# A change to a kernel

A Trainium2 kernel in raw Bass. Each change is traced through the code before it is run; then its result is given, and at the end why.

## The inputs

From the reference program:

~~~python
D_MODEL = 1024
BATCH = 1
SEQ = 512
DEPTH = 2
CHUNK = 64
N_MIXERS = 2
EPS = 1e-6
SSD_EXPAND = 2
SSD_D_INNER = SSD_EXPAND * D_MODEL
SSD_HEAD_DIM = 64
SSD_N_HEADS = SSD_D_INNER // SSD_HEAD_DIM
SSD_N_GROUPS = 8
SSD_HEADS_PER_GROUP = SSD_N_HEADS // SSD_N_GROUPS
SSD_D_STATE = 128
SSD_CONV_W = 4
SSD_BC_DIM = SSD_N_GROUPS * SSD_D_STATE
SSD_CONV_DIM = SSD_D_INNER + 2 * SSD_BC_DIM
SSD_IN_DIM = SSD_D_INNER + SSD_CONV_DIM + SSD_N_HEADS
SC_WIDTH = D_MODEL
SC_CONV_W = 3
FFN_HIDDEN = 2816
FFN_CONV_W = 3
N_SSD_LAYERS = (DEPTH + 1) // 2
N_SC_LAYERS = DEPTH // 2
kernel_name = "hybrid_ssd_shortconv_convffn_sandwich"
_drawn_inputs = setup_inputs
def setup_inputs(seed: int = 0) -> dict:
    key = jax.random.key(seed)
    ks = jax.random.split(key, 20)
    f32 = jnp.float32
    nrm = lambda k, shape, s: jax.random.normal(k, shape, f32) * s
    x = jax.random.normal(ks[0], (BATCH, SEQ, D_MODEL), f32)
    gains = lambda k: 1.0 + nrm(k, (DEPTH, D_MODEL), 0.02)
    dt0 = jnp.exp(jax.random.uniform(ks[8], (N_SSD_LAYERS, SSD_N_HEADS), f32,
                                     np.float32(np.log(1e-3)), np.float32(np.log(1e-1))))
    return {
        "x": x,
        "mix_pre_g": gains(ks[1]),
        "mix_post_g": gains(ks[2]),
        "ffn_pre_g": gains(ks[3]),
        "ffn_post_g": gains(ks[4]),
        "ssd_w_in": nrm(ks[5], (N_SSD_LAYERS, D_MODEL, SSD_IN_DIM), D_MODEL ** -0.5),
        "ssd_conv_w": nrm(ks[6], (N_SSD_LAYERS, SSD_CONV_W, SSD_CONV_DIM), SSD_CONV_W ** -0.5),
        "ssd_conv_b": nrm(ks[7], (N_SSD_LAYERS, SSD_CONV_DIM), 0.01),
        "ssd_dt_bias": dt0 + jnp.log(-jnp.expm1(-dt0)),
        "ssd_A_log": jnp.log(jax.random.uniform(ks[9], (N_SSD_LAYERS, SSD_N_HEADS), f32, 1.0, 16.0)),
        "ssd_D": 1.0 + nrm(ks[10], (N_SSD_LAYERS, SSD_N_HEADS), 0.1),
        "ssd_norm_w": 1.0 + nrm(ks[11], (N_SSD_LAYERS, SSD_D_INNER), 0.02),
        "ssd_w_out": nrm(ks[12], (N_SSD_LAYERS, SSD_D_INNER, D_MODEL), SSD_D_INNER ** -0.5),
        "sc_w_in": nrm(ks[13], (N_SC_LAYERS, D_MODEL, 3 * SC_WIDTH), D_MODEL ** -0.5),
        "sc_conv_w": nrm(ks[14], (N_SC_LAYERS, SC_CONV_W, SC_WIDTH), SC_CONV_W ** -0.5),
        "sc_w_out": nrm(ks[15], (N_SC_LAYERS, SC_WIDTH, D_MODEL), SC_WIDTH ** -0.5),
        "ffn_w_up": nrm(ks[16], (DEPTH, D_MODEL, 2 * FFN_HIDDEN), D_MODEL ** -0.5),
        "ffn_conv_w": nrm(ks[17], (DEPTH, FFN_CONV_W, FFN_HIDDEN), FFN_CONV_W ** -0.5),
        "ffn_conv_b": nrm(ks[18], (DEPTH, FFN_HIDDEN), 0.01),
        "ffn_w_down": nrm(ks[19], (DEPTH, FFN_HIDDEN, D_MODEL), FFN_HIDDEN ** -0.5),
    }
def setup_inputs(seed=0):
    import zlib
    import numpy as np
    out = dict(_drawn_inputs(seed))
    spreads = {}
    factors = {'ffn_post_g': 3.155, 'ssd_conv_b': 3.454, 'ffn_conv_b': 6.286}
    for name, (base, spread) in spreads.items():
        noise = np.random.default_rng([zlib.crc32(name.encode()), seed]).standard_normal(out[name].shape)
        drawn = base * np.exp(spread * noise) if base else spread * noise
        out[name] = __import__('jax').numpy.asarray(drawn.astype(out[name].dtype))
    for name, factor in factors.items():
        out[name] = (out[name] * factor).astype(out[name].dtype)
    return out
~~~

## The kernel

This version passes the check below. Parts that the changes do not touch are left out, as marked.

~~~python
from contextlib import ExitStack
import concourse.bass as bass
from concourse import mybir
F32 = mybir.dt.float32
F32R = mybir.dt.float32r
ALU = mybir.AluOpType
ACT = mybir.ActivationFunctionType
P = 128
EPS = 1e-6
KT = 8
def build(nc, x, mix_pre_g, mix_post_g, ffn_pre_g, ffn_post_g, ssd_w_in, ssd_conv_w, ssd_conv_b,
          ssd_dt_bias, ssd_A_log, ssd_D, ssd_norm_w, ssd_w_out, sc_w_in, sc_conv_w, sc_w_out,
          ffn_w_up, ffn_conv_w, ffn_conv_b, ffn_w_down, out):
    _, T, D = x.shape
    C = T // P
    DT = D // P
    DEPTH = mix_pre_g.shape[0]
# ... lines 18 to 28 left out
    W = sc_conv_w.shape[2]
    WT = W // P
    HIDDEN = ffn_conv_b.shape[1]
    FT = HIDDEN // P
    CW = ffn_conv_w.shape[1]
# ... lines 34 to 52 left out
    def col_sc_w(tap, t):
        return 3, CW * FT + tap * WT + t
# ... lines 55 to 76 left out
    SOURCES = []
# ... lines 78 to 83 left out
    U_UP, U_DOWN = [0, 0], [0, 0]
    for layer in range(DEPTH):
        if layer == 1:
            U_SC = len(SOURCES)
            SOURCES += [tall(w_sc, part * W + i * P) for i in range(WT) for part in (1, 2, 0)]
            U_SCO = len(SOURCES)
            SOURCES += [flat(sc_w_out[0], k) for k in range(WT)]
        U_UP[layer] = len(SOURCES)
        SOURCES += [tall(w_up[layer], half * HIDDEN + t * P) for t in range(FT) for half in range(2)]
        U_DOWN[layer] = len(SOURCES)
        SOURCES += [flat(ffn_w_down[layer], k) for k in range(FT)]
    U_END = len(SOURCES)
# ... lines 96 to 102 stand in the diff
        return u + 1 - sum(v <= u for v in FAST)
    def gate_of(n):
        return FAST[2 * n]
    SLOTS = 5
    USE, FREED = {}, []
# ... lines 108 to 111 left out
        elif u in FAST[::2]:
# ... lines 113 to 118 left out
    RAW_PLACE, RAW_COUNT, RAW_FREED = [], [], []
# ... lines 120 to 127 left out
    class Back:
        def __init__(self, nth, unit, groups, banks, tiles, gain, pre):
            self.nth, self.unit, self.groups, self.banks, self.tiles = nth, unit, groups, banks, tiles
            self.gain, self.pre = gain, pre
            self.end = unit + tiles
    LAST = 4
    back = [
        Back(0, U_OUT, [3] + [1] * (IT - 3 - LAST) + [LAST], [(6, 7), (0, 1), (2, 3), (4, 5)], IT, mix_post_g[0], (FFN_PRE, 0)),
        Back(1, U_DOWN[0], [2] + [1] * (FT - 2 - LAST) + [LAST], [(6, 7), (0, 1), (2, 3), (4, 5)], FT, ffn_post_g[0], (MIX_PRE, 1)),
        Back(2, U_SCO, [2] + [1] * (WT - 2 - LAST) + [LAST], [(4, 5), (6, 7), (0, 1), (2, 3)], WT, mix_post_g[1], (FFN_PRE, 1)),
# ... lines 138 to 148 stand in the diff
    HALF_T = T // 2
    RING, FIRST = 10, 2
    AHEAD = 2
    LAG = 3
    acs_dram = nc.dram_tensor("acs_dram", [HEADS, T], F32, kind="Internal").ap()
    ctx = ExitStack()
    with ctx:
        def sb(name, shape, dt=F32, stack=ctx):
            return stack.enter_context(nc.sbuf_tensor(name, shape, dt))
        def sem(name):
            return ctx.enter_context(nc.semaphore(name))
        bank = [ctx.enter_context(nc.psum_tensor(f"bank{n}", [P, 512], F32)) for n in range(8)]
        x_tok = sb("x_tok", [P, C, D])
        h_hi, h_lo = sb("h_hi", [P, DT, T], F32R), sb("h_lo", [P, DT, T], F32R)
# ... lines 163 to 207 left out
        with ExitStack() as rest:
# ... lines 209 to 212 left out
            r_row = sb("r_row", [P, 2, T], stack=rest)
            with ExitStack() as at_boundary:
                scaled = sb("scaled", [P, 2, D], stack=at_boundary)
            cpad = sb("cpad", [P, T + P], stack=rest)
            acc, side = (sb(n, [P, T], stack=rest) for n in ("acc", "side"))
            p1, p7, p6, pu = (sb(n, [P, HALF_T], stack=rest) for n in ("p1", "p7", "p6", "pu"))
            s_two, s_one = sb("s_two", [P, 2, HALF_D], stack=rest), sb("s_one", [P, HALF_D], stack=rest)
            w_raw_b = sb("w_raw_b", [P, 2, D], stack=rest)
            hid = sb("hid", [P, FT, T], stack=rest)
            hs_hi, hs_lo = sb("hs_hi", [P, RING, T], F32R, rest), sb("hs_lo", [P, RING, T], F32R, rest)
        def raw(u):
            return (w_raw if RAW_PLACE[u] < 2 else w_raw_b)[:, RAW_PLACE[u] % 2, :]
        def quarter(h, inner, late):
            return h[:, inner * (KT // 2):(inner + 1) * (KT // 2), late * HALF_T:(late + 1) * HALF_T]
        def tiles(block):
# ... lines 228 to 230 left out
        T_MADE = [5, 6, 8, 3]
# ... lines 232 to 238 left out
        w_hi_done, w_lo_done, unit_done = sem("w_hi_done"), sem("w_lo_done"), sem("unit_done")
        t_made, t_hi_done, t_lo_done = sem("t_made"), sem("t_hi_done"), sem("t_lo_done")
        s_made, prod_done, copied, summed_up = sem("s_made"), sem("prod_done"), sem("copied"), sem("summed_up")
# ... lines 242 to 261 left out
        gate_in, side_in, acc_done, tap_done, act_done, gated_done, hid_hi_done, hid_lo_done = (
            sem(n) for n in ("gate_in", "side_in", "acc_done", "tap_done", "act_done", "gated_done", "hid_hi_done", "hid_lo_done"))
        def one(page_col):
            return par[:, page_col[0], page_col[1]:page_col[1] + 1]
        HID0 = [0, FT, FT + WT]
        GROUP_BANKS = (6, 7, 0, 1, 0, 1)
        block = ctx.enter_context(nc.Block())
        @block.sync
        def _(sp):
            def load(u):
                src, view = SOURCES[u]
                if RAW_FREED[u] is not None:
                    of_pairs, count = RAW_FREED[u]
# ... lines 275 to 341 left out
        def _(act):
            split_at = [1]
            def splits_to(end):
                for u in range(split_at[0], min(end, U_END)):
                    act.wait_ge(raw_landed[RAW_PLACE[u]], RAW_COUNT[u])
                    if u == U_OUT + 3:
                        act.wait_ge(seg_done, GROUPS)
                    elif u == U_OUT + 4:
                        act.wait_ge(scan_done, GROUPS)
                    elif u >= U_OUT + SLOTS:
                        slot_free(u)
                    elif u >= 3:
                        act.wait_ge(unit_done, u - 2)
                    nc.scalar.activation(w_hi[slot(u)][:], raw(u), ACT.Copy).then_inc(w_hi_done, 1)
                    split_at[0] = u + 1
# ... lines 357 to 500 left out
            def boundary(b, first):
# ... lines 502 to 526 left out
                nc.scalar.activation(q_up[:, b.nth, :], x_sums[:, b.nth, :], ACT.Copy, bias=EPS * EPS, scale=EPS / D).then_inc(q_done, 1)
                splits_to(b.end + AHEAD + 2)
                act.wait_ge(row_mm, b.nth + 1)
                nc.scalar.copy(r_row[:, 0, :], bank[b.banks[3][0]][:]).then_inc(row_done, 1)
            def gate_conv(layer, t):
                n = HID0[2 * layer] + t
                act.wait_ge(gate_in, n + 1)
                if n:
                    act.wait_ge(gated_done, n)
                nc.scalar.activation(acc[:], cpad[:, CW - 1:CW - 1 + T], ACT.Identity, bias=one(col_ffn_b(layer, t)),
                                     scale=one(col_ffn_w(layer, CW - 1, t))).then_inc(acc_done, 1)
# ... lines 538 to 631 stand in the diff
            nc.scalar.activation(unread[:, 1:2], eps[:], ACT.Sqrt)
            boundary(back[0], True)
# ... lines 634 to 641 stand in the diff
            boundary(back[3], False)
        @block.vector
        def _(dve):
            split_at = [1]
            def splits_to(end):
                for u in range(split_at[0], min(end, U_END)):
                    dve.wait_ge(w_hi_done, nth(u))
                    nc.vector.tensor_tensor(w_lo[slot(u)][:], raw(u), w_hi[slot(u)][:].bitcast(F32),
                                            ALU.subtract).then_inc(w_lo_done, 1)
                    split_at[0] = u + 1
# ... lines 652 to 830 left out
            def taps(n, cols):
                dve.wait_ge(acc_done, n + 1)
                for tap in range(CW - 1):
                    if tap:
                        dve.wait_ge(tap_done, 2 * n + tap)
                    nc.vector.scalar_tensor_tensor(out=acc[:], in0=cpad[:, tap:tap + T], scalar=one(cols(tap)), in1=acc[:],
                                                   op0=ALU.mult, op1=ALU.add).then_inc(tap_done, 1)
# ... lines 838 to 884 stand in the diff
                nc.vector.tensor_tensor(side[:, HALF_T:], pu[:], p7[:], ALU.add).then_inc(summed_up, 1)
# ... lines 886 to 893 stand in the diff
                elif part == 1:
                    dve.wait_ge(t_made, at + 2)
                    nc.vector.tensor_tensor(b11, b12, b11, ALU.subtract).then_inc(t_made, 1)
                    whole(b22, 1, 1)
                elif part == 2:
                    dve.wait_ge(t_made, at + 4)
                    nc.vector.tensor_tensor(b12, b22, b12, ALU.subtract).then_inc(t_made, 1)
                    dve.wait_ge(t_made, at + 5)
                    nc.vector.tensor_tensor(b22, b22, b11, ALU.subtract).then_inc(t_made, 1)
                else:
# ... lines 904 to 911 stand in the diff
                dve.wait_ge(raw_landed[RAW_PLACE[u]], RAW_COUNT[u])
                dve.wait_ge(raw_landed[RAW_PLACE[u + 1]], RAW_COUNT[u + 1])
                if n:
                    dve.wait_ge(s1_lo_done, n)
                    dve.wait_ge(ss_lo_done, n)
                nc.vector.tensor_tensor(s_one[:], a21, a22, ALU.add).then_inc(s_made, 1)
                nc.vector.tensor_tensor(s3, a11, a21, ALU.subtract).then_inc(s_made, 1)
                dve.wait_ge(s_made, 4 * n + 1)
                nc.vector.tensor_tensor(s2, s_one[:], a11, ALU.subtract).then_inc(s_made, 1)
                dve.wait_ge(s_made, 4 * n + 3)
                nc.vector.tensor_tensor(a21, a12, s2, ALU.subtract).then_inc(s_made, 1)
            def gate_row(layer, t):
                u, n = U_UP[layer] + 2 * t, HID0[2 * layer] + t
                dve.wait_ge(unit_done, nth(u))
                if n:
                    dve.wait_ge(tap_done, 2 * n)
                nc.vector.tensor_tensor(cpad[:, CW - 1:CW - 1 + T], bank[UP_BANKS[layer][2 * (t % 2)]][:], r_row[:, 0, :],
                                        ALU.mult).then_inc(gate_in, 1)
            def gate_single(layer, t):
                dve.wait_ge(unit_done, nth(U_UP[layer] + 2 * t + 1))
# ... lines 932 to 1025 stand in the diff
            boundary(back[0])
            clear_pad(2)
            ffn_up(0)
            boundary(back[1])
# ... lines 1030 to 1037 stand in the diff
            boundary(back[3])
        @block.tensor
        def _(pe):
            def three(dst, wh, wl, xh, xl, start, stop, **more):
                nc.tensor.matmul(dst, wh, xh, start=start, stop=False, **more)
# ... lines 1043 to 1047 left out
            def unit(u, dst, behind={}):
                pe.wait_ge(w_lo_done, nth(u))
                hi, lo = w_hi[slot(u)], w_lo[slot(u)]
                for k in range(KT):
                    cols = slice(k * P, (k + 1) * P)
                    last = three(dst, hi[:, cols], lo[:, cols], h_hi[:, k, :], h_lo[:, k, :], k == 0, k == KT - 1)
                    if k in behind:
                        behind[k]()
                last.then_inc(unit_done, 1)
# ... lines 1057 to 1077 left out
            def project(b, in_hi, in_lo, landed, free, between={}):
                k0 = 0
                for n, size in enumerate(b.groups):
                    final = n == len(b.groups) - 1
                    for c in range(C):
                        if n == 0 and c in free:
                            free[c]()
                        for half in range(2):
                            dst = bank[b.banks[c][half]]
# ... lines 1087 to 1089 left out
                            for k in range(k0, k0 + size):
# ... lines 1091 to 1096 left out
                                x_hi, x_lo = in_hi[:, k % in_hi.shape[1], toks], in_lo[:, k % in_lo.shape[1], toks]
# ... lines 1098 to 1245 left out
                last.then_inc(y_sum_mm, 1)
            def q_taken():
                pe.wait_ge(q_done, 1)
            def y_out():
# ... lines 1250 to 1290 stand in the diff
                enter(b, banks)
                def single(t, half):
                    if t >= 2:
                        pe.wait_ge(gated_done if half else gate_in, HID0[2 * layer] + t - 1)
                    unit(U_UP[layer] + 2 * t + half, bank[banks[2 * (t % 2) + half]][:])
                for t in range(AHEAD // 2, PLAIN):
# ... lines 1297 to 1303 stand in the diff
            def hid_landed(first):
                def wait(k):
                    pe.wait_ge(hid_lo_done, first + k + 1)
# ... lines 1307 to 1339 stand in the diff
        "ssd_A_log", "ssd_D", "ssd_norm_w", "ssd_w_out", "sc_w_in", "sc_conv_w", "sc_w_out", "ffn_w_up", "ffn_conv_w",
        "ffn_conv_b", "ffn_w_down"]
def kernel(**inputs):
    import numpy as np
# ... lines 1344 to 1355 left out
~~~

## The check

Each version is built for the chip and then run in the instruction-level simulator with its race detector on. The run must end, and the outputs must be finite and agree with the reference within bounds. A version can fail by a data race, a semaphore race, a deadlock, NaN or inf, wrong values, a read of memory that it has not written, or a refusal by the build. The simulator fills memory that was never written with NaN and refuses most reads of bytes that still belong to an earlier tile. The race detector takes semaphore waits and drains, with what follows from them, as order. Queue order serves between TensorE's matmuls and transposes, except in the row-tile case below; on another engine it does not order a compute instruction's write after an earlier compute instruction's read, whatever the distance. It also counts as data races, when nothing orders them, two engines on one PSUM bank and 32-partition quadrant, reads included; two matmuls from different row tiles of one tiling mode into one bank and quadrant; and two Pool instructions in which different Q7 cores both read or both write the same 16 partitions, the cores being counted from each operand's start partition. A wait on an engine's compute instruction covers its earlier compute instructions. Most reads of SBUF or PSUM bytes last written under another tensor's name are refused, padding included.

## Change 1, to the kernel above

~~~diff
--- before.py
+++ after.py
@@ -96,7 +96,12 @@
     GU = 6
     PLAIN = 5
     FP = (FT - PLAIN + 1) // 2
-    FAST = [U_UP[layer] + 2 * (PLAIN + 2 * i) + half for layer in range(DEPTH) for i in range(FP) for half in range(2)]
+    SC_PAIRS = (3, 5, 7)
+    PAIRS = [FP, len(SC_PAIRS), FP]
+    PAIR0 = [0, FP, FP + len(SC_PAIRS)]
+    FAST = [U_UP[0] + 2 * (PLAIN + 2 * i) + half for i in range(FP) for half in range(2)]
+    FAST += [U_SC + 3 * i + half for i in SC_PAIRS for half in range(2)]
+    FAST += [U_UP[1] + 2 * (PLAIN + 2 * i) + half for i in range(FP) for half in range(2)]
     PRODUCTS = 7
     READ = {"A11 A12": 2, "S3 S2": 4, "S4 A22": 6, "S1": 7}
     def nth(u):
@@ -138,11 +143,13 @@
         Back(3, U_DOWN[1], [2] + [1] * (FT - 2 - LAST) + [LAST], [(4, 5), (6, 7), (0, 1), (2, 3)], FT, ffn_post_g[1], None),
     ]
     UP_BANKS = [(6, 7, 0, 1), (4, 5, 6, 7)]
-    SC_BANKS = (6, 7, 0, 1, 2, 3)
-    PAIR_BANKS = [(0, 2, 3, 4, 5), (6, 0, 1, 2, 3)]
+    SC_BANKS = (6, 7, 0)
+    def sc_bank(i, part):
+        return 1 + part if i == 1 else SC_BANKS[part]
+    PAIR_BANKS = [(0, 2, 3, 4, 5), (1, 2, 3, 4, 5), (6, 0, 1, 2, 3)]
     AT_P1, AT_P2, AT_P7, AT_P3, AT_P5 = range(5)
-    def pair_bank(layer, which):
-        return PAIR_BANKS[layer][which]
+    def pair_bank(stage, which):
+        return PAIR_BANKS[stage][which]
     SUM_C11, SUM_C21, SUM_U, SUM_C12, SUM_C22 = range(1, 6)
     COPY_P1, COPY_P7, COPY_P6 = range(1, 4)
     SUMS, COPIES = 5, 3
@@ -538,94 +545,133 @@
             def gate_silu(layer, t):
                 act.wait_ge(tap_done, 2 * (HID0[2 * layer] + t) + 2)
                 nc.scalar.activation(acc[:], acc[:], ACT.Silu).then_inc(act_done, 1)
-            def aa_high(layer, i):
-                n, u = FP * layer + i, gate_of(FP * layer + i)
+            def aa_high(stage, i):
+                n, u = PAIR0[stage] + i, gate_of(PAIR0[stage] + i)
                 act.wait_ge(raw_landed[RAW_PLACE[u]], RAW_COUNT[u])
                 slot_free((n, "A11 A12"))
                 nc.scalar.activation(w_hi[slot((n, "A11 A12"))][:], raw(u), ACT.Copy).then_inc(aa_hi_done, 1)
-            def ss_high(layer, i):
-                n = FP * layer + i
+            def ss_high(stage, i):
+                n = PAIR0[stage] + i
                 act.wait_ge(s_made, 4 * n + 3)
                 slot_free((n, "S3 S2"))
                 nc.scalar.activation(w_hi[slot((n, "S3 S2"))][:], s_two[:].rearrange("p a n -> p (a n)"), ACT.Copy).then_inc(ss_hi_done, 1)
-            def sa_high(layer, i):
-                n, u = FP * layer + i, gate_of(FP * layer + i)
+            def sa_high(stage, i):
+                n, u = PAIR0[stage] + i, gate_of(PAIR0[stage] + i)
                 act.wait_ge(s_made, 4 * n + 4)
                 slot_free((n, "S4 A22"))
                 nc.scalar.activation(w_hi[slot((n, "S4 A22"))][:], raw(u + 1), ACT.Copy).then_inc(sa_hi_done, 1)
-            def s1_high(layer, i):
-                n = FP * layer + i
+            def s1_high(stage, i):
+                n = PAIR0[stage] + i
                 act.wait_ge(s_made, 4 * n + 1)
                 slot_free((n, "S1"))
                 nc.scalar.activation(w_hi[slot((n, "S1"))][:, 0:HALF_D], s_one[:], ACT.Copy).then_inc(s1_hi_done, 1)
-            def t_high(layer, k):
-                act.wait_ge(t_made, 8 * layer + T_MADE[k])
+            def t_high(stage, k):
+                act.wait_ge(t_made, 8 * stage + T_MADE[k])
                 nc.scalar.activation(t_part(hs_hi, k), tiles(T_RAW[k]), ACT.Copy).then_inc(t_hi_done, 1)
             hid_at = [0]
-            def hid_high(layer, end):
-                for k in range(hid_at[0], min(end, FT)):
-                    act.wait_ge(gated_done, HID0[2 * layer] + k + 1)
+            def hid_high(stage, end):
+                for k in range(hid_at[0], min(end, back[stage].tiles)):
+                    act.wait_ge(gated_done, HID0[stage] + k + 1)
                     if k >= RING:
-                        act.wait_ge(unit_done, nth(U_DOWN[layer] + k - RING))
+                        act.wait_ge(unit_done, nth(back[stage].unit + k - RING))
                     elif k >= FIRST:
-                        act.wait_ge(prod_done, PRODUCTS * FP * (layer + 1))
+                        act.wait_ge(prod_done, PRODUCTS * (PAIR0[stage] + PAIRS[stage]))
                     nc.scalar.activation(hs_hi[:, k % RING, :], hid[:, k, :], ACT.Copy).then_inc(hid_hi_done, 1)
                     hid_at[0] = k + 1
             def ffn_up(layer):
                 for t in range(PLAIN):
-                    u, end = U_UP[layer] + 2 * t, gate_of(FP * layer)
+                    u, end = U_UP[layer] + 2 * t, gate_of(PAIR0[2 * layer])
                     splits_to(min(u + 4, end))
                     if t in (2, 3):
-                        t_high(layer, 2 * (t - 2))
-                        t_high(layer, 2 * (t - 2) + 1)
+                        t_high(2 * layer, 2 * (t - 2))
+                        t_high(2 * layer, 2 * (t - 2) + 1)
                     elif t == 4:
-                        aa_high(layer, 0)
-                        ss_high(layer, 0)
-                        sa_high(layer, 0)
+                        aa_high(2 * layer, 0)
+                        ss_high(2 * layer, 0)
+                        sa_high(2 * layer, 0)
                     gate_conv(layer, t)
                     splits_to(min(u + 5, end))
                     if t == PLAIN - 1:
-                        s1_high(layer, 0)
+                        s1_high(2 * layer, 0)
                     gate_silu(layer, t)
                 hid_at[0] = 0
                 for i in range(FP):
-                    n, t, more = FP * layer + i, PLAIN + 2 * i, i + 1 < FP
+                    n, t, more = PAIR0[2 * layer] + i, PLAIN + 2 * i, i + 1 < FP
                     single = gate_of(n) + 2
                     split_at[0] = single
-                    act.wait_ge(prod_done, PRODUCTS * n + 1)
-                    if n:
-                        act.wait_ge(summed_up, SUMS * n)
-                    nc.scalar.copy(p1[:], bank[pair_bank(layer, AT_P1)][:, 0:HALF_T]).then_inc(copied, 1)
-                    splits_to(single + 1)
-                    act.wait_ge(prod_done, PRODUCTS * n + 3)
-                    nc.scalar.copy(p7[:], bank[pair_bank(layer, AT_P7)][:, 0:HALF_T]).then_inc(copied, 1)
-                    splits_to(single + 2)
-                    act.wait_ge(prod_done, PRODUCTS * n + 4)
-                    nc.scalar.copy(p6[:], bank[pair_bank(layer, AT_P1)][:, 0:HALF_T]).then_inc(copied, 1)
+                    copies(2 * layer, i, single + 1)
                     if more:
-                        aa_high(layer, i + 1)
-                        ss_high(layer, i + 1)
-                        sa_high(layer, i + 1)
+                        aa_high(2 * layer, i + 1)
+                        ss_high(2 * layer, i + 1)
+                        sa_high(2 * layer, i + 1)
                     else:
-                        hid_high(layer, FIRST)
+                        hid_high(2 * layer, FIRST)
                         splits_to(single + 3)
                     gate_conv(layer, t)
                     gate_silu(layer, t)
                     if more:
-                        s1_high(layer, i + 1)
+                        s1_high(2 * layer, i + 1)
                         gate_conv(layer, t + 1)
                         gate_silu(layer, t + 1)
                 for k in range(2, FT):
                     splits_to(U_DOWN[layer] + k + 1)
-                    hid_high(layer, k + 2)
-            def sc_in(i):
-                u, n = U_SC + 3 * i, HID0[1] + i
-                splits_to(u + 4)
+                    hid_high(2 * layer, k + 2)
+            def sc_conv(i):
+                n = HID0[1] + i
                 act.wait_ge(gate_in, n + 1)
+                act.wait_ge(gated_done, n)
                 nc.scalar.activation(acc[:], cpad[:, CW - 1:CW - 1 + T], ACT.Copy, scale=one(col_sc_w(CW - 1, i))).then_inc(acc_done, 1)
-                splits_to(u + 6)
-                act.wait_ge(gated_done, n + 1)
-                nc.scalar.activation(hs_hi[:, i, :], hid[:, i, :], ACT.Copy).then_inc(hid_hi_done, 1)
+            def copies(stage, i, behind):
+                n = PAIR0[stage] + i
+                act.wait_ge(prod_done, PRODUCTS * n + 1)
+                if n:
+                    act.wait_ge(summed_up, SUMS * n)
+                nc.scalar.copy(p1[:], bank[pair_bank(stage, AT_P1)][:, 0:HALF_T]).then_inc(copied, 1)
+                splits_to(behind)
+                act.wait_ge(prod_done, PRODUCTS * n + 3)
+                nc.scalar.copy(p7[:], bank[pair_bank(stage, AT_P7)][:, 0:HALF_T]).then_inc(copied, 1)
+                splits_to(behind + 1)
+                act.wait_ge(prod_done, PRODUCTS * n + 4)
+                nc.scalar.copy(p6[:], bank[pair_bank(stage, AT_P1)][:, 0:HALF_T]).then_inc(copied, 1)
+            def sc_up():
+                end = gate_of(PAIR0[1])
+                for i in range(SC_PAIRS[0]):
+                    u = U_SC + 3 * i
+                    splits_to(min(u + 4, end))
+                    if i == 2:
+                        aa_high(1, 0)
+                        ss_high(1, 0)
+                        sa_high(1, 0)
+                        s1_high(1, 0)
+                    sc_conv(i)
+                    if i == 1:
+                        t_high(1, 0)
+                    splits_to(min(u + 6, end))
+                    if i == 1:
+                        t_high(1, 1)
+                        t_high(1, 2)
+                        t_high(1, 3)
+                hid_at[0] = 0
+                for j, i in enumerate(SC_PAIRS):
+                    last = gate_of(PAIR0[1] + j) + 2
+                    split_at[0] = last
+                    splits_to(last + 1)
+                    copies(1, j, last + 2)
+                    if j + 1 < PAIRS[1]:
+                        splits_to(last + 4)
+                        aa_high(1, j + 1)
+                        sc_conv(i)
+                        ss_high(1, j + 1)
+                        sa_high(1, j + 1)
+                        s1_high(1, j + 1)
+                        sc_conv(i + 1)
+                    else:
+                        hid_high(1, FIRST)
+                        splits_to(last + 4)
+                        sc_conv(i)
+                for k in range(2, WT):
+                    splits_to(U_SCO + k + 1)
+                    hid_high(1, k + 2)
             splits_to(U_OUT + SLOTS)
             act.wait_ge(y_sum_mm, 1)
             nc.scalar.activation(q_tok[:], bank[5][:, 0:C], ACT.Copy, bias=EPS * EPS, scale=EPS / INNER).then_inc(q_done, 1)
@@ -634,8 +680,7 @@
             ffn_up(0)
             nc.scalar.activation(unread[:, 2:3], eps[:], ACT.Sqrt)
             boundary(back[1], False)
-            for i in range(WT):
-                sc_in(i)
+            sc_up()
             boundary(back[2], False)
             ffn_up(1)
             nc.scalar.activation(unread[:, 2:3], eps[:], ACT.Sqrt)
@@ -838,47 +883,47 @@
             def low_hidden(n, at, tile):
                 dve.wait_ge(hid_hi_done, n + 1)
                 nc.vector.tensor_tensor(hs_lo[:, at, :], tile, hs_hi[:, at, :].bitcast(F32), ALU.subtract).then_inc(hid_lo_done, 1)
-            sides, hid_at = [0], [0]
-            def hid_low(layer, end):
-                for k in range(hid_at[0], min(end, FT)):
-                    low_hidden(HID0[2 * layer] + k, k % RING, hid[:, k, :])
+            hid_at = [0]
+            def hid_low(stage, end):
+                for k in range(hid_at[0], min(end, back[stage].tiles)):
+                    low_hidden(HID0[stage] + k, k % RING, hid[:, k, :])
                     hid_at[0] = k + 1
             def gate_taps(layer, t):
                 taps(HID0[2 * layer] + t, lambda tap: col_ffn_w(layer, tap, t))
-            def aa_low(layer, i):
-                n, u = FP * layer + i, gate_of(FP * layer + i)
+            def aa_low(stage, i):
+                n, u = PAIR0[stage] + i, gate_of(PAIR0[stage] + i)
                 at = slot((n, "A11 A12"))
                 dve.wait_ge(aa_hi_done, n + 1)
                 nc.vector.tensor_tensor(w_lo[at][:], raw(u), w_hi[at][:].bitcast(F32), ALU.subtract).then_inc(aa_lo_done, 1)
-            def ss_low(layer, i):
-                n = FP * layer + i
+            def ss_low(stage, i):
+                n = PAIR0[stage] + i
                 at = slot((n, "S3 S2"))
                 dve.wait_ge(ss_hi_done, n + 1)
                 nc.vector.tensor_tensor(w_lo[at][:], s_two[:].rearrange("p a n -> p (a n)"), w_hi[at][:].bitcast(F32),
                                         ALU.subtract).then_inc(ss_lo_done, 1)
-            def sa_low(layer, i):
-                n, u = FP * layer + i, gate_of(FP * layer + i)
+            def sa_low(stage, i):
+                n, u = PAIR0[stage] + i, gate_of(PAIR0[stage] + i)
                 at = slot((n, "S4 A22"))
                 dve.wait_ge(sa_hi_done, n + 1)
                 nc.vector.tensor_tensor(w_lo[at][:], raw(u + 1), w_hi[at][:].bitcast(F32), ALU.subtract).then_inc(sa_lo_done, 1)
-            def s1_low(layer, i):
-                n = FP * layer + i
+            def s1_low(stage, i):
+                n = PAIR0[stage] + i
                 at, cols = slot((n, "S1")), slice(0, HALF_D)
                 dve.wait_ge(s1_hi_done, n + 1)
                 nc.vector.tensor_tensor(w_lo[at][:, cols], s_one[:], w_hi[at][:, cols].bitcast(F32),
                                         ALU.subtract).then_inc(s1_lo_done, 1)
-            def t_low(layer, k):
-                dve.wait_ge(t_hi_done, 4 * layer + k + 1)
+            def t_low(stage, k):
+                dve.wait_ge(t_hi_done, 4 * stage + k + 1)
                 nc.vector.tensor_tensor(t_part(hs_lo, k), tiles(T_RAW[k]), t_part(hs_hi, k).bitcast(F32),
                                         ALU.subtract).then_inc(t_lo_done, 1)
             early, late = (cpad[:, CW - 1 + n * HALF_T:CW - 1 + (n + 1) * HALF_T] for n in range(2))
             def last_sums(layer, i):
-                n = FP * layer + i
+                n = PAIR0[2 * layer] + i
                 dve.wait_ge(copied, COPIES * n + COPY_P6)
                 dve.wait_ge(prod_done, PRODUCTS * (n + 1))
-                nc.vector.tensor_tensor(pu[:], p6[:], bank[pair_bank(layer, AT_P5)][:, 0:HALF_T], ALU.add).then_inc(summed_up, 1)
+                nc.vector.tensor_tensor(pu[:], p6[:], bank[pair_bank(2 * layer, AT_P5)][:, 0:HALF_T], ALU.add).then_inc(summed_up, 1)
                 dve.wait_ge(summed_up, SUMS * n + SUM_U)
-                nc.vector.tensor_tensor(late, pu[:], bank[pair_bank(layer, AT_P3)][:, 0:HALF_T], ALU.add).then_inc(summed_up, 1)
+                nc.vector.tensor_tensor(late, pu[:], bank[pair_bank(2 * layer, AT_P3)][:, 0:HALF_T], ALU.add).then_inc(summed_up, 1)
                 dve.wait_ge(summed_up, SUMS * n + SUM_C12)
                 whole = cpad[:, CW - 1:CW - 1 + T]
                 nc.vector.tensor_tensor(whole, whole, r_row[:, 0, :], ALU.mult).then_inc(gate_in, 1)
@@ -886,8 +931,8 @@
             def whole(dst, inner, late):
                 nc.vector.tensor_tensor(tiles(dst), quarter(h_hi, inner, late).bitcast(F32), quarter(h_lo, inner, late).bitcast(F32),
                                         ALU.add).then_inc(t_made, 1)
-            def block_sums(layer, part):
-                at = 8 * layer
+            def block_sums(stage, part):
+                at = 8 * stage
                 if part == 0:
                     whole(b11, 0, 0)
                     whole(b12, 0, 1)
@@ -904,8 +949,8 @@
                     whole(b21, 1, 0)
                     dve.wait_ge(t_made, at + 7)
                     nc.vector.tensor_tensor(b21, b21, b22, ALU.subtract).then_inc(t_made, 1)
-            def weight_sums(layer, i):
-                n, u = FP * layer + i, gate_of(FP * layer + i)
+            def weight_sums(stage, i):
+                n, u = PAIR0[stage] + i, gate_of(PAIR0[stage] + i)
                 a11, a12 = raw(u)[:, 0:HALF_D], raw(u)[:, HALF_D:]
                 a21, a22 = raw(u + 1)[:, 0:HALF_D], raw(u + 1)[:, HALF_D:]
                 s3, s2 = s_two[:, 0, :], s_two[:, 1, :]
@@ -932,94 +977,168 @@
                 dve.wait_ge(act_done, FT * layer + t + 1)
                 nc.vector.tensor_tensor(hid[:, t, :], bank[UP_BANKS[layer][2 * (t % 2) + 1]][:], acc[:], ALU.mult).then_inc(gated_done, 1)
             def gate_pair(layer, t):
-                n = FP * layer + (t - PLAIN) // 2
+                n = PAIR0[2 * layer] + (t - PLAIN) // 2
                 dve.wait_ge(summed_up, SUMS * (n + 1))
                 dve.wait_ge(act_done, FT * layer + t + 1)
-                dve.wait_ge(t_lo_done, 4 * (layer + 1))
+                dve.wait_ge(t_lo_done, 4 * (2 * layer + 1))
                 nc.vector.tensor_tensor(hid[:, t, :], side[:], acc[:], ALU.mult).then_inc(gated_done, 1)
             def ffn_up(layer):
                 for t in range(PLAIN):
-                    u, end = U_UP[layer] + 2 * t, gate_of(FP * layer)
+                    u, end = U_UP[layer] + 2 * t, gate_of(PAIR0[2 * layer])
                     gate_row(layer, t)
                     splits_to(min(u + 4, end))
                     if t == 1:
-                        block_sums(layer, 1)
+                        block_sums(2 * layer, 1)
                     elif t == 2:
-                        block_sums(layer, 3)
+                        block_sums(2 * layer, 3)
                     elif t == 3:
-                        t_low(layer, 1)
-                        t_low(layer, 2)
+                        t_low(2 * layer, 1)
+                        t_low(2 * layer, 2)
                     elif t == 4:
-                        aa_low(layer, 0)
+                        aa_low(2 * layer, 0)
                     gate_taps(layer, t)
                     splits_to(min(u + 5, end))
                     if t < 2:
-                        block_sums(layer, 2 * t)
+                        block_sums(2 * layer, 2 * t)
                     elif t == 2:
-                        t_low(layer, 0)
+                        t_low(2 * layer, 0)
                     elif t == 3:
-                        weight_sums(layer, 0)
+                        weight_sums(2 * layer, 0)
                     elif t == 4:
-                        ss_low(layer, 0)
+                        ss_low(2 * layer, 0)
                     gate_single(layer, t)
-                sa_low(layer, 0)
-                t_low(layer, 3)
-                s1_low(layer, 0)
+                sa_low(2 * layer, 0)
+                t_low(2 * layer, 3)
+                s1_low(2 * layer, 0)
                 hid_at[0] = 0
                 for i in range(FP):
-                    n, t, more = FP * layer + i, PLAIN + 2 * i, i + 1 < FP
+                    n, t, more = PAIR0[2 * layer] + i, PLAIN + 2 * i, i + 1 < FP
                     single = gate_of(n) + 2
                     split_at[0] = single
                     splits_to(single + 1)
                     dve.wait_ge(copied, COPIES * n + COPY_P1)
                     dve.wait_ge(prod_done, PRODUCTS * n + 2)
                     dve.wait_ge(tap_done, 2 * (HID0[2 * layer] + t))
-                    nc.vector.tensor_tensor(early, p1[:], bank[pair_bank(layer, AT_P2)][:, 0:HALF_T], ALU.add).then_inc(summed_up, 1)
+                    nc.vector.tensor_tensor(early, p1[:], bank[pair_bank(2 * layer, AT_P2)][:, 0:HALF_T], ALU.add).then_inc(summed_up, 1)
                     splits_to(single + 2)
                     if more:
-                        weight_sums(layer, i + 1)
-                        aa_low(layer, i + 1)
+                        weight_sums(2 * layer, i + 1)
+                        aa_low(2 * layer, i + 1)
                     else:
-                        hid_low(layer, FIRST)
+                        hid_low(2 * layer, FIRST)
                         splits_to(single + 3)
                     dve.wait_ge(copied, COPIES * n + COPY_P6)
                     dve.wait_ge(prod_done, PRODUCTS * n + 6)
                     if i:
                         dve.wait_ge(gated_done, HID0[2 * layer] + t - 1)
-                    nc.vector.tensor_tensor(side[:, 0:HALF_T], p6[:], bank[pair_bank(layer, AT_P7)][:, 0:HALF_T],
+                    nc.vector.tensor_tensor(side[:, 0:HALF_T], p6[:], bank[pair_bank(2 * layer, AT_P7)][:, 0:HALF_T],
                                             ALU.add).then_inc(summed_up, 1)
                     last_sums(layer, i)
                     if more:
-                        ss_low(layer, i + 1)
+                        ss_low(2 * layer, i + 1)
                     gate_taps(layer, t)
                     if more:
-                        sa_low(layer, i + 1)
+                        sa_low(2 * layer, i + 1)
                     gate_pair(layer, t)
                     if more:
                         gate_row(layer, t + 1)
-                        s1_low(layer, i + 1)
+                        s1_low(2 * layer, i + 1)
                         gate_taps(layer, t + 1)
                         gate_single(layer, t + 1)
                 for k in range(2, FT):
                     splits_to(U_DOWN[layer] + k + 1)
-                    hid_low(layer, k + 2)
-            def sc_in(i):
-                u, n = U_SC + 3 * i, HID0[1] + i
-                banks = [SC_BANKS[3 * (i % 2) + part] for part in range(3)]
-                dve.wait_ge(unit_done, nth(u))
-                nc.vector.tensor_tensor(side[:], bank[banks[0]][:], r_row[:, 1, :], ALU.mult).then_inc(side_in, 1)
-                sides[0] += 1
-                splits_to(u + 4)
-                dve.wait_ge(side_in, sides[0])
-                dve.wait_ge(unit_done, nth(u + 1))
-                nc.vector.tensor_tensor(cpad[:, CW - 1:CW - 1 + T], side[:], bank[banks[1]][:], ALU.mult).then_inc(gate_in, 1)
-                splits_to(u + 5)
-                taps(n, lambda tap: col_sc_w(tap, i))
-                dve.wait_ge(unit_done, nth(u + 2))
-                dve.wait_ge(tap_done, 2 * n + 2)
-                nc.vector.tensor_tensor(hid[:, i, :], bank[banks[2]][:], acc[:], ALU.mult).then_inc(gated_done, 1)
-                splits_to(u + 6)
-                low_hidden(n, i, hid[:, i, :])
+                    hid_low(2 * layer, k + 2)
+            def sc_scaled(i):
+                dve.wait_ge(unit_done, nth(U_SC + 3 * i))
+                nc.vector.tensor_tensor(side[:], bank[sc_bank(i, 0)][:], r_row[:, 1, :], ALU.mult).then_inc(side_in, 1)
+            def sc_product(i):
+                dve.wait_ge(side_in, i + 1)
+                dve.wait_ge(unit_done, nth(U_SC + 3 * i + 1))
+                nc.vector.tensor_tensor(cpad[:, CW - 1:CW - 1 + T], side[:], bank[sc_bank(i, 1)][:], ALU.mult).then_inc(gate_in, 1)
+            def sc_taps(i):
+                taps(HID0[1] + i, lambda tap: col_sc_w(tap, i))
+            def sc_gated(i):
+                dve.wait_ge(unit_done, nth(U_SC + 3 * i + 2))
+                dve.wait_ge(tap_done, 2 * (HID0[1] + i) + 2)
+                nc.vector.tensor_tensor(hid[:, i, :], bank[sc_bank(i, 2)][:], acc[:], ALU.mult).then_inc(gated_done, 1)
+            def sc_pair_product(j, i):
+                n = PAIR0[1] + j
+                whole = cpad[:, CW - 1:CW - 1 + T]
+                dve.wait_ge(prod_done, PRODUCTS * (n + 1))
+                nc.vector.tensor_tensor(pu[:], p6[:], bank[pair_bank(1, AT_P5)][:, 0:HALF_T], ALU.add).then_inc(summed_up, 1)
+                dve.wait_ge(summed_up, SUMS * n + SUM_U)
+                nc.vector.tensor_tensor(late, pu[:], bank[pair_bank(1, AT_P3)][:, 0:HALF_T], ALU.add).then_inc(summed_up, 1)
+                dve.wait_ge(summed_up, SUMS * n + SUM_C12)
+                nc.vector.tensor_tensor(whole, whole, r_row[:, 1, :], ALU.mult).then_inc(side_in, 1)
+                nc.vector.tensor_tensor(side[:, HALF_T:], pu[:], p7[:], ALU.add).then_inc(summed_up, 1)
+                dve.wait_ge(side_in, i + 1)
+                dve.wait_ge(summed_up, SUMS * n + SUM_C22)
+                nc.vector.tensor_tensor(whole, whole, side[:], ALU.mult).then_inc(gate_in, 1)
+            def sc_up():
+                end = gate_of(PAIR0[1])
+                for i in range(SC_PAIRS[0]):
+                    u = U_SC + 3 * i
+                    sc_scaled(i)
+                    splits_to(min(u + 4, end))
+                    if i < 2:
+                        block_sums(1, 2 * i)
+                    else:
+                        weight_sums(1, 0)
+                        aa_low(1, 0)
+                    sc_product(i)
+                    if i < 2:
+                        block_sums(1, 2 * i + 1)
+                    else:
+                        t_low(1, 0)
+                        ss_low(1, 0)
+                    splits_to(min(u + 5, end))
+                    sc_taps(i)
+                    if i == 2:
+                        t_low(1, 1)
+                    sc_gated(i)
+                    splits_to(min(u + 6, end))
+                sa_low(1, 0)
+                t_low(1, 2)
+                s1_low(1, 0)
+                t_low(1, 3)
+                hid_at[0] = 0
+                for j, i in enumerate(SC_PAIRS):
+                    n, more = PAIR0[1] + j, j + 1 < PAIRS[1]
+                    last = gate_of(n) + 2
+                    split_at[0] = last
+                    splits_to(last + 1)
+                    dve.wait_ge(copied, COPIES * n + COPY_P1)
+                    dve.wait_ge(prod_done, PRODUCTS * n + 2)
+                    dve.wait_ge(tap_done, 2 * (HID0[1] + i))
+                    nc.vector.tensor_tensor(early, p1[:], bank[pair_bank(1, AT_P2)][:, 0:HALF_T], ALU.add).then_inc(summed_up, 1)
+                    splits_to(last + 3)
+                    if more:
+                        weight_sums(1, j + 1)
+                    else:
+                        hid_low(1, FIRST)
+                    dve.wait_ge(copied, COPIES * n + COPY_P6)
+                    dve.wait_ge(prod_done, PRODUCTS * n + 6)
+                    dve.wait_ge(gated_done, HID0[1] + i)
+                    dve.wait_ge(t_lo_done, 8)
+                    nc.vector.tensor_tensor(side[:, 0:HALF_T], p6[:], bank[pair_bank(1, AT_P7)][:, 0:HALF_T],
+                                            ALU.add).then_inc(summed_up, 1)
+                    splits_to(last + 4)
+                    sc_pair_product(j, i)
+                    if more:
+                        aa_low(1, j + 1)
+                    sc_taps(i)
+                    sc_gated(i)
+                    if more:
+                        ss_low(1, j + 1)
+                        sc_scaled(i + 1)
+                        sa_low(1, j + 1)
+                        sc_product(i + 1)
+                        s1_low(1, j + 1)
+                        sc_taps(i + 1)
+                        sc_gated(i + 1)
+                for k in range(2, WT):
+                    splits_to(U_SCO + k + 1)
+                    hid_low(1, k + 2)
             def clear_pad(n):
                 nc.vector.memset(cpad[:, 0:CW - 1], 0.0).then_inc(pads_done, 1)
                 dve.wait_ge(pads_done, n)
@@ -1030,8 +1149,7 @@
             clear_pad(3)
             nc.vector.tensor_tensor(r_row[:, 1, :], r_row[:, 0, :], r_row[:, 0, :], ALU.mult).then_inc(row2_done, 1)
             dve.wait_ge(row2_done, 1)
-            for i in range(WT):
-                sc_in(i)
+            sc_up()
             boundary(back[2])
             clear_pad(4)
             ffn_up(1)
@@ -1250,41 +1368,45 @@
                 y_taken()
                 sum_y()
             project(back[0], y_hi, y_lo, y_landed, {1: z_taken, 2: y_taken}, {(3, 0): y_out, (3, 1): q_taken})
-            def block(layer, i, part, late, which, x_hi, x_lo, start, stop):
-                n = FP * layer + i
+            def block(stage, i, part, late, which, x_hi, x_lo, start, stop):
+                n = PAIR0[stage] + i
                 at = slot((n, part))
-                dst = bank[pair_bank(layer, which)][:, 0:HALF_T]
+                dst = bank[pair_bank(stage, which)][:, 0:HALF_T]
                 for k in range(KT // 2):
                     cols = slice(late * HALF_D + k * P, late * HALF_D + (k + 1) * P)
                     last = three(dst, w_hi[at][:, cols], w_lo[at][:, cols], x_hi[:, k, :], x_lo[:, k, :],
                                  start and k == 0, stop and k == KT // 2 - 1, skip_group_check=not start)
                 last.then_inc(prod_done, 1)
-            def up_pair(layer, i):
-                n = FP * layer + i
+            def by_blocks(stage, i):
+                n = PAIR0[stage] + i
                 t_hi, t_lo = ([t_part(hs, k) for k in range(4)] for hs in (hs_hi, hs_lo))
                 pe.wait_ge(aa_lo_done, n + 1)
                 if n:
                     pe.wait_ge(summed_up, SUMS * n)
-                if i == 0:
-                    pe.wait_ge(gated_done, HID0[2 * layer] + PLAIN - 1)
-                block(layer, i, "A11 A12", 0, AT_P1, quarter(h_hi, 0, 0), quarter(h_lo, 0, 0), True, True)
-                block(layer, i, "A11 A12", 1, AT_P2, quarter(h_hi, 1, 0), quarter(h_lo, 1, 0), True, True)
+                if i == 0 and stage == 1:
+                    pe.wait_ge(side_in, 2)
+                    pe.wait_ge(gate_in, HID0[stage] + 2)
+                    pe.wait_ge(gated_done, HID0[stage] + 2)
+                elif i == 0:
+                    pe.wait_ge(gated_done, HID0[stage] + PLAIN - 1)
+                block(stage, i, "A11 A12", 0, AT_P1, quarter(h_hi, 0, 0), quarter(h_lo, 0, 0), True, True)
+                block(stage, i, "A11 A12", 1, AT_P2, quarter(h_hi, 1, 0), quarter(h_lo, 1, 0), True, True)
                 pe.wait_ge(ss_lo_done, n + 1)
                 if i == 0:
-                    pe.wait_ge(t_lo_done, 4 * layer + 2)
-                block(layer, i, "S3 S2", 0, AT_P7, t_hi[0], t_lo[0], True, True)
+                    pe.wait_ge(t_lo_done, 4 * stage + 2)
+                block(stage, i, "S3 S2", 0, AT_P7, t_hi[0], t_lo[0], True, True)
                 pe.wait_ge(copied, COPIES * n + COPY_P1)
-                block(layer, i, "S3 S2", 1, AT_P1, t_hi[1], t_lo[1], False, True)
+                block(stage, i, "S3 S2", 1, AT_P1, t_hi[1], t_lo[1], False, True)
                 pe.wait_ge(sa_lo_done, n + 1)
-                block(layer, i, "S4 A22", 0, AT_P3, quarter(h_hi, 1, 1), quarter(h_lo, 1, 1), True, True)
+                block(stage, i, "S4 A22", 0, AT_P3, quarter(h_hi, 1, 1), quarter(h_lo, 1, 1), True, True)
                 pe.wait_ge(copied, COPIES * n + COPY_P7)
                 if i == 0:
-                    pe.wait_ge(t_lo_done, 4 * layer + 3)
-                block(layer, i, "S4 A22", 1, AT_P7, t_hi[2], t_lo[2], False, True)
+                    pe.wait_ge(t_lo_done, 4 * stage + 3)
+                block(stage, i, "S4 A22", 1, AT_P7, t_hi[2], t_lo[2], False, True)
                 pe.wait_ge(s1_lo_done, n + 1)
                 if i == 0:
-                    pe.wait_ge(t_lo_done, 4 * layer + 4)
-                block(layer, i, "S1", 0, AT_P5, t_hi[3], t_lo[3], True, True)
+                    pe.wait_ge(t_lo_done, 4 * stage + 4)
+                block(stage, i, "S1", 0, AT_P5, t_hi[3], t_lo[3], True, True)
             def up(layer):
                 b = back[2 * layer]
                 banks = UP_BANKS[layer]
@@ -1297,7 +1419,7 @@
                     single(t, 0)
                     single(t, 1)
                 for i in range(FP):
-                    up_pair(layer, i)
+                    by_blocks(2 * layer, i)
                     if i + 1 < FP:
                         single(PLAIN + 2 * i + 1, 0)
                         single(PLAIN + 2 * i + 1, 1)
@@ -1307,33 +1429,39 @@
                 return wait
             def hid_taken(layer, count):
                 def wait():
-                    pe.wait_ge(copied, COPIES * FP * (layer + 1))
+                    pe.wait_ge(copied, COPIES * (PAIR0[2 * layer] + FP))
                     pe.wait_ge(gated_done, HID0[2 * layer] + FT - 1)
-                    pe.wait_ge(summed_up, SUMS * (FP * (layer + 1) - 1) + count)
+                    pe.wait_ge(summed_up, SUMS * (PAIR0[2 * layer] + FP - 1) + count)
                 return wait
             def pairs_taken(layer):
                 return {0: hid_taken(layer, 0), 2: hid_taken(layer, SUM_C21), 3: hid_taken(layer, SUM_C12)}
             up(0)
             project(back[1], hs_hi, hs_lo, hid_landed(HID0[0]), pairs_taken(0))
             enter(back[1], SC_BANKS)
-            for n in range(AHEAD, 3 * WT):
-                i, part = n // 3, n % 3
-                if i >= 2:
-                    if part == 0:
-                        pe.wait_ge(side_in, i - 1)
-                    elif part == 1:
-                        pe.wait_ge(gate_in, HID0[1] + i - 1)
-                    else:
-                        pe.wait_ge(gated_done, HID0[1] + i - 1)
-                unit(U_SC + n, bank[SC_BANKS[n % 6]][:])
-            def sc_taken(gated):
-                def wait():
-                    pe.wait_ge(side_in, WT if gated else WT - 1)
-                    pe.wait_ge(gate_in, HID0[1] + WT - 1)
-                    if gated:
-                        pe.wait_ge(gated_done, HID0[1] + gated)
-                return wait
-            project(back[2], hs_hi, hs_lo, hid_landed(HID0[1]), {1: sc_taken(0), 2: sc_taken(WT - 1), 3: sc_taken(WT)})
+            for i in range(WT):
+                for part in range(3):
+                    if 3 * i + part < AHEAD or i in SC_PAIRS and part == 1:
+                        continue
+                    if i in SC_PAIRS and part == 0:
+                        by_blocks(1, SC_PAIRS.index(i))
+                        continue
+                    if i >= 2:
+                        if part == 0:
+                            pe.wait_ge(side_in, i - 1)
+                        elif part == 1:
+                            pe.wait_ge(gate_in, HID0[1] + i - 1)
+                        else:
+                            pe.wait_ge(gated_done, HID0[1] + (i if i > 2 else 1))
+                    unit(U_SC + 3 * i + part, bank[sc_bank(i, part)][:])
+            def sums_taken():
+                pe.wait_ge(summed_up, SUMS * (PAIR0[1] + PAIRS[1]))
+            def parts_taken():
+                pe.wait_ge(side_in, WT - 1)
+                pe.wait_ge(gate_in, HID0[1] + WT - 1)
+            def all_taken():
+                pe.wait_ge(copied, COPIES * (PAIR0[1] + PAIRS[1]))
+                pe.wait_ge(gated_done, HID0[1] + WT)
+            project(back[2], hs_hi, hs_lo, hid_landed(HID0[1]), {0: sums_taken, 1: parts_taken, 2: all_taken})
             up(1)
             project(back[3], hs_hi, hs_lo, hid_landed(HID0[2]), pairs_taken(1))
 _INS = ["x", "mix_pre_g", "mix_post_g", "ffn_pre_g", "ffn_post_g", "ssd_w_in", "ssd_conv_w", "ssd_conv_b", "ssd_dt_bias",
~~~

### Trace

1. The diff in order.
- Constants: `SC_PAIRS = (3, 5, 7)`, `PAIRS`, `PAIR0`; `FAST` gains six shortconv units. This moves `nth`, `gate_of`, and the slot plan.
- Banks: `SC_BANKS` shrinks to (6, 7, 0), `sc_bank` is new, and `PAIR_BANKS` gets a middle row (1, 2, 3, 4, 5).
- ScalarE: the helpers take `stage` in place of `layer`. `hid_high` now takes its limit and unit from `back[stage]`. `copies` is factored out, and `sc_up` replaces `sc_in`.
- VectorE: the same renaming, `hid_low` limited by `back[stage].tiles`, new `sc_scaled`, `sc_product`, `sc_pair_product` and `sc_up`.
- TensorE: `block` and `by_blocks` are staged, the shortconv loop is rewritten, and new waits go to `project(back[2], ...)`.

2. Numbers. FT = 2816/128 = 22, WT = 1024/128 = 8, and FP = (22 − 5 + 1)//2 = 9. So `PAIRS` = [9, 3, 9], `PAIR0` = [0, 9, 12], and `HID0` = [0, 22, 30]. `FAST` holds 18 + 6 + 18 units, and `gate_of(n)` = `FAST[2n]` agrees: gate_of(9) is U_SC + 9, gate_of(12) is U_UP[1] + 10. The old form `FP * layer + i` would have put layer 1 at 9; it is 12 now, and every printed use goes through `PAIR0`. Whether the left-out `slot` and `FREED` lines derive their pairs from `FAST` alone is not printed; the visible `elif u in FAST[::2]` does.

3. Stage 0 up to the pairs. `ffn_up(0)` passes `2 * layer` = 0. `t_high` waits `8 * 0 + T_MADE[k]`, `by_blocks(0, i)` waits `t_lo_done` at 2, 3, 4, and `gate_pair` waits `4 * (2 * layer + 1)` = 4. These are the old numbers. `copies(0, i, single + 1)` issues copy p1, `splits_to(single + 1)`, p7, `splits_to(single + 2)`, p6, the same sequence as the removed lines. `copies` is defined below `ffn_up` in the same function, but the call happens later, so the name is bound by then.

4. Which entry is `back[stage]`? The list is `Back(0, U_OUT, ..., IT, ...)`, `Back(1, U_DOWN[0], ..., FT, ...)`, `Back(2, U_SCO, ..., WT, ...)`, `Back(3, U_DOWN[1], ..., FT, ...)`. Stages run 0 for the first FFN, 1 for the shortconv, 2 for the second FFN. The projection that consumes stage 0's `hid` is `project(back[1], hs_hi, hs_lo, hid_landed(HID0[0]), ...)`. So stage s is consumed by `back[s + 1]`, whereas `hid_high` reads `back[stage].tiles` and `back[stage].unit`. For stage 0 that is the SSD output projection: tiles = IT, unit = U_OUT. IT's own line is left out, but ssd_w_out has 2048 rows, and the tile count over it is 16.

5. `hid_high(0, end)` by hand. `hid_high(0, FIRST)` makes k = 0 and 1. Then `for k in range(2, FT)` calls `hid_high(2 * layer, k + 2)`: k = 2 makes tiles 2 and 3, k = 3 makes 4, and k = 14 makes 15. At k = 15 the call has end 17, but `range(hid_at[0], min(17, 16))` is range(16, 16) and is empty. The calls to k = 21 are empty too. `hid_hi_done` ends stage 0 at 16, not 22. `hid_low` has the same limit, so `hid_lo_done` ends at 16.

6. Could a race come before that? For k ≥ `RING` = 10, the wait is `unit_done` at `nth(back[0].unit + k - RING)` = nth(U_OUT + 0) for k = 10, long satisfied. The write of `hs_hi[:, 0, :]` then has no direct wait on the projection's read for U_DOWN[0] + 0. Tile m = k + 1 is, however, written after `splits_to(U_DOWN[0] + m)`, whose last split is unit U_DOWN[0] + m − 1. That split calls `slot_free(u)` over five slots, so if the left-out body waits for the unit five uses back, U_DOWN[0] + m − 6 is done. For m = 10 this is unit 4, past unit 0. Earlier waits of the ACT queue hold for its later instructions, so the overwrite is ordered under that reading. `hs_lo` on VectorE is written after `hid_hi_done`, which carries the same order. A race here is therefore not shown.

7. TensorE's side. `hid_landed(first)` waits `hid_lo_done` at `first + k + 1`. For `back[1]` the groups are [2], sixteen of 1, then [4], so k runs 0 to 21. The call of the landed callback lies in left-out lines, but its argument is the tile index. At k = 16 the wait is for 17, with 16 the most reached from stage 0.

8. Can later increments raise the count? ScalarE goes from `ffn_up(0)` to `boundary(back[1], False)`, which waits `row_mm` at b.nth + 1 = 2 and follows the projection's output. The next `hid_hi_done` increments are in `sc_up`, behind that boundary. VectorE likewise is in `boundary(back[1])` before `sc_up`. TensorE is stopped before it finishes `project(back[1])`, so nothing can supply the seventeenth increment. The cycle is closed: TensorE waits for hidden tile 16, ScalarE and VectorE wait for the projection.

9. The same index elsewhere. Stage 1 uses back[1].tiles = 22: `for k in range(2, WT)` ends at `hid_high(1, 9)`, which reaches tile 8 and waits `gated_done` at 22 + 9 = 31, while the shortconv gives 30. Its `low_hidden` would also want `hid_hi_done` at 23 from a count six behind. Stage 2 would stop at back[2].tiles = 8 of 22. Each is a stall, but none is reached.

10. Remaining places, briefly. In `sc_up` on VectorE, `sc_gated(1)` reads `sc_bank(1, 2)` = 3, and `by_blocks(1, 0)` waits `gated_done` at 24 before writing banks 1 to 5, which closes tile 1. `sc_gated(2)` uses bank 0, outside that row. For a pair tile, part 2 goes to bank 0 with `gated_done` at 22 + i, the previous tile's read, which closes. `sc_pair_product` multiplies `whole` in place after `SUM_C12`, and `side` after `SUM_C22` and `side_in`. The operands are fp32 in SBUF with at most one PSUM input, which VectorE may take.

11. Weighing. The off-by-one stage index starves the first FFN's down projection of hidden tiles 16 to 21 on every schedule. The stale `unit` wait is a possible race only if `slot_free` were weaker than it looks. The forecast is a hang in `project(back[1])`, at the wait for `hid_lo_done` of 17.

Verdict before the run: it deadlocks (chance of passing: 3 in 100).

### Result

The version deadlocked.

~~~text
DeadlockException: Deadlock detected!
simulate(): machine quiescent with 10 timeline(s) still parked — deadlock:
  Core 0: PE waits for DVE, DVE waits for ACT, ACT waits for PE.
  Core 0: PE is stuck at I-9605 (EventSemaphore, just before kernel.py:1216): hid_lo_done (Sem202) is 16 and must be >= 17. DVE I-4631 (TensorTensor, kernel.py:885) would add 1, but comes 191 instructions after I-4311, where DVE is stuck; 16 more instructions would add to it.
  Core 0: DVE is stuck at I-4311 (TensorTensor, kernel.py:694): w_hi_done (Sem116) is 111 and must be >= 112. ACT I-1824 (Activation, kernel.py:362) would add 1, but ACT is stuck at it; 74 more instructions would add to it.
  Core 0: ACT is stuck at I-1824 (Activation, kernel.py:362): unit_done (Sem118) is 106 and must be >= 107. PE I-9629 (Matmult, kernel.py:1218) would add 1, but comes 24 instructions after I-9605, where PE is stuck; 79 more instructions would add to it.
  Core 0: SP is stuck at I-348 (DMACopy, kernel.py:284): w_lo_done (Sem117) is 111 and must be >= 112. DVE I-4311 (TensorTensor, kernel.py:694) would add 1, but DVE is stuck at it; 74 more instructions would add to 
~~~

## Trying a fix

Steps 4 and 5 found it. PE's `hid_lo_done` 16 against 17 is `back[0].tiles` against tile 16. ACT stops before step 8's `row_mm`, in a split wanting `unit_done` 107; DVE needs that split's `w_hi_done` 112. Both helpers, and the `unit` wait, need `back[stage + 1]`.

~~~diff
--- before.py
+++ after.py
@@ -571,8 +571,8 @@
             hid_at = [0]
             def hid_high(stage, end):
-                for k in range(hid_at[0], min(end, back[stage].tiles)):
+                for k in range(hid_at[0], min(end, back[stage + 1].tiles)):
                     act.wait_ge(gated_done, HID0[stage] + k + 1)
                     if k >= RING:
-                        act.wait_ge(unit_done, nth(back[stage].unit + k - RING))
+                        act.wait_ge(unit_done, nth(back[stage + 1].unit + k - RING))
                     elif k >= FIRST:
                         act.wait_ge(prod_done, PRODUCTS * (PAIR0[stage] + PAIRS[stage]))
@@ -886,5 +886,5 @@
             hid_at = [0]
             def hid_low(stage, end):
-                for k in range(hid_at[0], min(end, back[stage].tiles)):
+                for k in range(hid_at[0], min(end, back[stage + 1].tiles)):
                     low_hidden(HID0[stage] + k, k % RING, hid[:, k, :])
                     hid_at[0] = k + 1
~~~

The limits become 22, 8 and 22, so `hid_lo_done` reaches 22, 30 and 52, which `hid_landed` asks for. The ring wait again names the consuming projection's unit, as in the removed FFN lines. The main risk is the shortconv part, which has not yet run: its slot and raw-buffer plan rests on left-out lines, and a race or stall there could show. Its printed bank and count waits close when recounted, so a pass is likely. Chance of passing: 84 in 100.

The patched version passed the check.

The run confirms the cause and the patched version as a whole; it was not run on a chip. The patch cures the fault: both helpers make every tile that the consuming projection waits for. It takes back no part of the change. No run tested the reuse-wait line alone, and step 6 leaves a race there unproven. No further printed place needs mending.

## Why change 1 failed

The code's own loop bound against the consumer's wait decides it: a wait for at least a count ends only if that count can be reached without the waiter passing that wait. In the passing kernel `min(end, FT)` and `U_DOWN[layer]` protected the FFN stages, and `sc_in` made each shortconv tile by itself.

A chip would hang as well: the Trainium skill's page on hangs names an unsatisfiable set of semaphore waits as a usual cause.

The trace in hindsight. Steps 4, 5 and 7 decided it, and step 11's forecast named the wait that the run printed.

Step 8 is false on where ScalarE parks: "ScalarE goes from `ffn_up(0)` to `boundary(back[1], False)`". TensorE's next unit is U_DOWN[0] + 16 at `unit_done` 107, so `w_hi_done` 112 is U_DOWN[0] + 21, split by `splits_to` at k = 21 inside `ffn_up(0)`. ScalarE and VectorE never reach the boundary.

Step 6 rested on the left-out `slot_free`. The gap 112 − 107 = 5 supports its five-slot reading for this unit. IT = 16 in step 4 was inferred, and the count of 16 bears it out. The stalls of step 9 were never run; the patched version removes their cause in the same lines.

To carry over. When a helper's fixed bound is replaced by a field of an indexed list, check that the index names the entry that the bound belongs to, here the consumer's. Then compare each count that the consumer waits for with the total of increments that can come before it passes that wait.
